# A change to a kernel

A Trainium2 kernel in Tile for eight cores. Each change is traced through the code before it is run; then its result is given, and at the end why.

## The inputs

From the reference program:

~~~python
D_MODEL = 1024
BATCH = 1
SEQ = 1024
DEPTH = 1
HEAD_DIM = 64
ATT_HEADS = 8
ATT_WIDTH = ATT_HEADS * HEAD_DIM
RWKV_HEADS = 8
RWKV_WIDTH = RWKV_HEADS * HEAD_DIM
MIX_WIDTH = ATT_WIDTH + RWKV_WIDTH
D_FF = 2816
N_DIRS = 2
DECAY_LORA = 64
ICLR_LORA = 64
GATE_LORA = 128
DILATED_PATTERNS = ((128, 1), (512, 4), (2048, 16))
ROPE_THETA = 10000.0
NORM_EPS = 1e-6
GN_EPS = 64e-5
ATT_IN = 3 * ATT_WIDTH
RWKV_IN = 3 * RWKV_WIDTH + N_DIRS * DECAY_LORA + N_DIRS * ICLR_LORA + GATE_LORA
IN_WIDTH = ATT_IN + RWKV_IN
kernel_name = "hymba_rwkv7_dilated_macaron_block"
_drawn_inputs = setup_float32
def setup_float32(seed: int = 0) -> dict:
    key = jax.random.key(0)
    keys = iter(jax.random.split(key, 40))
    def rnd(shape, scale):
        return scale * jax.random.normal(next(keys), (DEPTH,) + shape, jnp.float32)
    def gain(shape):
        return 1.0 + rnd(shape, 0.05)
    def unif(shape, lo, hi):
        return jax.random.uniform(next(keys), (DEPTH,) + shape, jnp.float32, lo, hi)
    x = jax.random.normal(next(keys), (BATCH, SEQ, D_MODEL), jnp.float32)
    return {
        "x": x,
        "ffn1_pre_g": gain((D_MODEL,)),
        "ffn1_w_gate": rnd((D_MODEL, D_FF), D_MODEL ** -0.5),
        "ffn1_w_up": rnd((D_MODEL, D_FF), D_MODEL ** -0.5),
        "ffn1_w_down": rnd((D_FF, D_MODEL), D_FF ** -0.5),
        "ffn1_post_g": gain((D_MODEL,)),
        "mix_pre_g": gain((D_MODEL,)),
        "w_in": rnd((D_MODEL, IN_WIDTH), D_MODEL ** -0.5),
        "rwkv_mu_prev": unif((RWKV_IN,), 0.0, 0.5),
        "rwkv_mu_next": unif((RWKV_IN,), 0.0, 0.5),
        "rwkv_w0": unif((N_DIRS, RWKV_WIDTH), -4.0, 1.0),
        "rwkv_w2": rnd((N_DIRS, DECAY_LORA, RWKV_WIDTH), 0.5 * DECAY_LORA ** -0.5),
        "rwkv_a0": rnd((N_DIRS, RWKV_WIDTH), 0.3),
        "rwkv_a2": rnd((N_DIRS, ICLR_LORA, RWKV_WIDTH), 0.5 * ICLR_LORA ** -0.5),
        "rwkv_g2": rnd((GATE_LORA, RWKV_WIDTH), GATE_LORA ** -0.5),
        "rwkv_k_k": 0.85 + rnd((RWKV_WIDTH,), 0.05),
        "rwkv_k_a": gain((RWKV_WIDTH,)),
        "rwkv_r_k": rnd((RWKV_HEADS, HEAD_DIM), 0.1),
        "rwkv_lnx_w": gain((RWKV_WIDTH,)),
        "rwkv_lnx_b": rnd((RWKV_WIDTH,), 0.02),
        "attn_out_g": gain((ATT_WIDTH,)),
        "w_out": rnd((MIX_WIDTH, D_MODEL), MIX_WIDTH ** -0.5),
        "mix_post_g": gain((D_MODEL,)),
        "ffn2_pre_g": gain((D_MODEL,)),
        "ffn2_w_gate": rnd((D_MODEL, D_FF), D_MODEL ** -0.5),
        "ffn2_w_up": rnd((D_MODEL, D_FF), D_MODEL ** -0.5),
        "ffn2_w_down": rnd((D_FF, D_MODEL), D_FF ** -0.5),
        "ffn2_post_g": gain((D_MODEL,)),
    }
def setup_float32(seed=0):
    import zlib
    import numpy as np
    out = dict(_drawn_inputs(seed))
    spreads = {}
    factors = {'rwkv_w2': 4.219,
     'rwkv_k_k': 123.809,
     'rwkv_k_a': 2.857,
     'rwkv_lnx_w': 3.8,
     'rwkv_lnx_b': 23.374,
     'ffn2_post_g': 3.939,
     'attn_out_g': 3.042,
     'rwkv_r_k': 4.221}
    for name, (base, spread) in spreads.items():
        noise = np.random.default_rng([zlib.crc32(name.encode()), seed]).standard_normal(out[name].shape)
        drawn = base * np.exp(spread * noise) if base else spread * noise
        out[name] = __import__('jax').numpy.asarray(drawn.astype(out[name].dtype))
    for name, factor in factors.items():
        out[name] = (out[name] * factor).astype(out[name].dtype)
    return out
def setup_inputs():
    return {k: jnp.asarray(v).astype(jnp.bfloat16) for k, v in setup_float32(0).items()}
~~~

## The kernel

This version passes the check below. Parts that the changes do not touch are left out, as marked.

~~~python
import math
import ml_dtypes
import numpy as np
import concourse.bass as bass
from concourse import mybir
from concourse.libnrt import PhysicalAddress, logical_to_physical_core_id
from concourse.replica_groups import get_dma_mask_from_physical
A = mybir.AluOpType
F = mybir.ActivationFunctionType
X = mybir.AxisListType.X
BF = mybir.dt.bfloat16
F32 = mybir.dt.float32
GRP = [list(range(8))]
D, FF, H, HD, S = 1024, 2816, 8, 64, 1024
ALL = ("core_a", "core_b", "hbm")
CW = math.exp(-0.5)
KAPPA = 1.194731830736173
def _route(arm, src, dst):
    base = arm.logical - arm.logical % 8
    ps, pd = (logical_to_physical_core_id(base + r) for r in (src, dst))
    pa = PhysicalAddress.from_phys(pd)
    return dict(pid=pa.pnc, routing_id=pa.rid, dma_engine_mask=get_dma_mask_from_physical(ps, pd))
def _engines(arm, src, dst):
    return _route(arm, src, dst)["dma_engine_mask"].bit_count()
# ... lines 25 to 75 left out
def kernel(tc, ins, outs):
    nc = tc.nc
    PE, V, ACT, G, SP = nc.tensor, nc.vector, nc.scalar, nc.gpsimd, nc.sync
# ... lines 79 to 82 left out
    EARLY = off['cos'][0]
    from contextlib import ExitStack
    with ExitStack() as top:
# ... lines 86 to 91 left out
        xs2 = wp1.tile([128, 2, D], BF, name="xs2")
# ... lines 93 to 98 left out
        con = cp.tile([128, EARLY], BF, name="con")
        ACT.dma_start(out=con[:, 0:128], in_=cdram[:, 0:128])
        def C(k):
            a, b = off[k]
            return con[:, a:b] if b <= EARLY else con2[:, a - EARLY:b - EARLY]
        mhalf = cp.tile([128, 8], F32, name="mhalf")
        G.memset(mhalf[:], -0.5)
        def gcol(name, eng=SP):
            b = cp.tile([128, 8], BF, name=name + "_gb")
            eng.dma_start(out=b[:], in_=ins[name][0].rearrange("(k p) -> p k", p=128))
            return b
        def grow(name, n=D, pool=cp):
            t = pool.tile([128, n], BF, name=name + "_gr")
            SP.dma_start(out=t[:], in_=ins[name][0:1, :].broadcast_to([128, n]))
            return t
        gp1 = gcol("ffn1_pre_g", ACT)
        gp1f = cp.tile([128, 8], F32, name="gp1f")
        G.tensor_copy(gp1f[:], gp1[:])
        yall = [cp.tile([128, 8, 64], BF, name=f"yall{i}") for i in range(2)]
        class Ordered:
            def __init__(self, eng):
                self.eng, self.last = eng, None
            def __getattr__(self, name):
                fn = getattr(self.eng, name)
                def call(*a, **k):
                    d_ = fn(*a, **k)
                    if self.last is not None:
                        tc.add_manual_dep(d_.ins, self.last.ins.name, NOSYNC, reason="in order")
                    self.last = d_
                    return d_
                return call
        SYNC = mybir.DependencyInfo(mybir.DependencyClass.Sync, mybir.DependencyReason.DATA)
        NOSYNC = mybir.DependencyInfo(mybir.DependencyClass.NoSync, mybir.DependencyReason.DATA)
        def after(d_, trig):
            tc.add_manual_dep(d_.ins, trig.ins.name, SYNC, reason="collective first")
        def gate(trig):
            g = sp.tile([1, 1], F32, name="gate_t", bufs=4)
            m = G.memset(g[:], 0.0)
            tc.add_manual_dep(m.ins, trig.ins.name, NOSYNC, reason="behind the send")
            return m
        def rstd_of(ss):
            v = sp.tile([128, 1], F32, name="rs_v", bufs=2)
            V.scalar_tensor_tensor(v[:], ss[:, 0:1], 1e-6, ss[:, 1:2], A.add, A.add)
            r = sp.tile([128, 1], F32, name="rs_r", bufs=2)
            G.tensor_tensor(r[:], v[:], mhalf[:, 0:1], A.pow)
            return r
        def warm(alloc, rhs, n):
            t = alloc()
            for _ in range(n):
                PE.matmul(t[:], C("ident"), rhs, start=True, stop=True)
        HH = [slice(0, 512), slice(512, 1024)]
        def sumsq(srcs):
            ss = sp.tile([128, 2], F32, name="ss", bufs=2)
            for i in range(2):
                junk = sp.tile([128, 512], BF, name="junk", bufs=2)
                ACT.activation(junk[:], srcs[i], F.Square, scale=1.0 / 32, accum_out=ss[:, i:i + 1])
            return ss
        variance = []
        def squares(srcs):
            ss = sp.tile([128, 4], F32, name="ss", bufs=2)
            for i, p in enumerate(srcs):
                junk = sp.tile([128, 512], BF, name="junk", bufs=2)
# ... lines 161 to 164 left out
                elif i < len(srcs) - 1:
                    a_ = sp.tile([128, 1], F32, name="ss_a", bufs=2)
                    V.tensor_tensor(a_[:], acc, ss[:, i:i + 1], A.add)
                    acc = a_[:]
                else:
                    v = sp.tile([128, 1], F32, name="rs_v", bufs=2)
                    variance.append(V.scalar_tensor_tensor(v[:], acc, 1e-6, ss[:, i:i + 1], A.add, A.add))
                    r = sp.tile([128, 1], F32, name="rs_r", bufs=2)
                    G.tensor_tensor(r[:], v[:], mhalf[:, 0:1], A.pow)
                    yield r
        def drive(gen):
            r = None
            for r in gen:
                pass
            return r
        def post(pf, gq, scale, dst):
            w = D // len(pf)
            sq, r = squares([p[:] for p in pf]), None
            for i in range(len(pf)):
                c_ = slice(w * i, w * i + w)
                next(sq)
                if i == len(pf) - 1:
                    r = drive(sq)
                d_ = V.scalar_tensor_tensor(dst[:, c_], pf[i][:], scale, gq[:, c_], A.mult, A.mult)
                if i == len(pf) - 1:
                    tc.add_manual_dep(d_.ins, variance[-1].ins.name, NOSYNC, reason="the norm first")
            return r
        def pre_T(src, alloc):
            th = [alloc(i) for i in range(2)]
            for k in range(8):
                PE.matmul(th[k // 4][:, k % 4, :], src[:, k * 128:(k + 1) * 128], C("ident"), start=(k % 4 == 0), stop=False)
            return th
        def add_T(th, pf, gq, srcf, scale, gb, gbf, h):
            pgb = sp.tile([128, D], BF, name="pgb")
            r = post(pf, gq, scale, pgb)
            rd = sp.tile([128, 128], BF, name="rd")
            V.tensor_scalar(rd[:], C("ident"), r[:], None, A.mult)
            hT = [sp.tile([128, 4, 128], BF, name=f"hT{i}") for i in range(2)]
# ... lines 203 to 209 left out
            for i in range(2):
                d_ = V.scalar_tensor_tensor(h[:, HH[i]], pgb[:, HH[i]], r[:], srcf[:, HH[i]], A.mult, A.add)
                tc.add_manual_dep(d_.ins, ev.ins.name, NOSYNC, reason="the projection first")
            rz = drive(squares([h[:, HH[i]] for i in range(2)]))
            return (lambda k: hT[k // 4][:, k % 4, :]), rz
        wi = wip.tile([128, 8, 3456], BF, name="wi")
# ... lines 216 to 220 left out
        for i, (f0, nf) in enumerate(F1):
            t = wp1.tile([128, 2, 8, nf * 128], BF, name=f"wgu{i}")
            wgu.append(t)
        wd1 = wp1.tile([128, 11, D], BF, name="wd1")
        win = ins["w_in"][0].rearrange("(k p) n -> p k n", p=128)
        prow = cp.tile([16, 128], BF, name="prow")
        G.memset(prow[:], 0.0)
        wbd = cp.tile([128, 2, 128], BF, name="wbd")
        G.memset(wbd[:], 0.0)
        w0r = cp.tile([1, 128], BF, name="w0r")
        g2s = cp.tile([128, 64], BF, name="g2s")
        lnw, lnb, ago = (cp.tile([128, 64], BF, name=n_) for n_ in ("lnw", "lnb", "ago"))
        gpm, gp2 = cp.tile([128, 8], BF, name="gpm"), cp.tile([128, 8], BF, name="gp2")
        gq1 = wp1.tile([128, D], BF, name="gq1")
        on128, on64 = cp.tile([128, 128], BF, name="on128"), cp.tile([64, 1], BF, name="on64")
        on1, onf = cp.tile([1, 128], BF, name="on1"), cp.tile([128, 128], F32, name="onf")
# ... lines 237 to 260 left out
        def load(o_, i_, n=2):
            d_ = SP.dma_start(out=o_, in_=i_)
            for _ in range(min(n, len(small))):
                a_, b_ = small.pop(0)
                SP.dma_start(out=a_, in_=b_)
            return d_
        def load_wi(a_, b_, g=None):
            d_ = load(wi[:, :, a_:b_], win[:, :, a_:b_], 3)
            if g is not None:
                after(d_, g)
# ... lines 271 to 281 left out
        fall = [wp1.tile([128, 512], BF, name=f"fall{i}") for i in range(2)]
        fmine = [wp1.tile([128, 512], BF, name=f"fmine{i}") for i in range(2)]
        h1 = sp.tile([128, D], F32, name="h1")
        with tc.psum_pool(name="f1a", bufs=1) as pfp, tc.psum_pool(name="f1b", bufs=3) as ps:
            hT2 = wp1.tile([128, 8, 2, 128], BF, name="hT2")
            for j in range(2):
                pt = ps.tile([128, 8, 128], BF, name="ptr", tag="gu")
# ... lines 289 to 297 left out
            rdf, rbc = wp1.tile([128, 2, 128], F32, name="rdf"), wp1.tile([128, 2, 128], F32, name="rbc")
            for j in range(2):
                ss = sp.tile([128, 1], F32, name="ss1", bufs=2)
                junk = wp1.tile([128, D], BF, name="junk1", bufs=2)
                ACT.activation(junk[:], xs2[:, j, :], F.Square, scale=1.0 / 32, accum_out=ss[:])
                V.tensor_scalar(ss[:], ss[:], 1e-6, None, A.add)
                r = sp.tile([128, 1], F32, name="rs_r", bufs=2)
                G.tensor_tensor(r[:], ss[:], mhalf[:, 0:1], A.pow)
                V.tensor_scalar(rdf[:, j], C("ident"), r[:], None, A.mult)
            aT = wp1.tile([128, 11, 256], BF, name="aT1")
            gus = []
            for i, (f0, nf) in enumerate(F1):
                for j in range(nf):
                    gu = ps.tile([128, 2, 256], F32, name="gu")
# ... lines 312 to 316 left out
                    if f0 + j == 1:
                        pr = pfp.tile([128, 256], F32, name="pr")
# ... lines 319 to 322 left out
                    for c, gu in gus:
                        gn = wp1.tile([128, 2, 256], F32, name="gn", bufs=2)
                        V.tensor_tensor(gn[:], gu[:], rbc[:].rearrange("p a b -> p (a b)").unsqueeze(1).broadcast_to([128, 2, 256]), A.mult)
                        sl = wp1.tile([128, 256], BF, name="sl", bufs=2)
# ... lines 327 to 329 left out
            pf2 = [[pfp.tile([128, 512], F32, name=f"pf{j}{i}") for i in range(2)] for j in range(2)]
            def down(j, hh, last=True):
                for c in range(11):
                    PE.matmul(pf2[j][hh][:], aT[:, c, 128 * j:128 * j + 128],
                              wd1[:, c, hh * 512:(hh + 1) * 512], start=(c == 0), stop=(c == 10 and last))
            with tc.collective(replica_groups=GRP, shared_outs=[f_[:] for f_ in fall], sems=1, stream="pair") as cc:
# ... lines 336 to 346 left out
                g1 = G.tensor_copy(sp.tile([1, 1], BF, name="gate_b")[:], fmine[1][0:1, 0:1])
            for hh in range(2):
                down(0, hh, False)
            th = pre_T(xs, lambda i: ps.tile([128, 4, 128], F32, name="th", tag="gu"))
# ... lines 351 to 354 left out
            dum = sp.tile([1, 1], F32, name="dum")
            ACT.activation(dum[:], fmine[0][0:1, 0:1], F.Exp, scale=0.0)
            warm(lambda: ps.tile([128, 512], F32, name="wu", tag="gu"), fall[1][:], 8)
            gpmf, gp2f = sp.tile([128, 8], F32, name="gpmf"), sp.tile([128, 8], F32, name="gp2f")
# ... lines 359 to 361 left out
            hb = sp.tile([128, D], BF, name="h1b")
            for i in range(2):
                G.tensor_copy(hb[:, HH[i]], h1[:, HH[i]])
            pcp = ps.tile([128, 16], BF, name="pcp", tag="gu")
            PE.transpose(pcp[:], prow[:], con[0:16, 0:16])
            pcol, pcb, cen = cp.tile([128, 16], F32, name="pcol"), cp.tile([128, 16], BF, name="pcb"), cp.tile([128, 5], F32, name="cen")
# ... lines 368 to 373 left out
            omka = cp.tile([128, 1], F32, name="omka")
            G.tensor_scalar(omka[:], kac, -1.0, 1.0, A.mult, A.add)
            a0h = cp.tile([128, 1], F32, name="a0h")
# ... lines 377 to 382 left out
        con2 = ex.tile([128, ncon - EARLY], BF, name="con2")
        everyR = ex2.tile([128, 8, 128], BF, name="everyR")
        everyA = ex.tile([128, 8, 324], BF, name="everyA")
        lall = ex2.tile([128, 8, 3, 130], BF, name="lall")
        mineR = wip.tile([128, 8, 128], BF, name="mineR")
        mineA = wip.tile([128, 8, 324], BF, name="mineA")
        lm = wip.tile([128, 3, 130], BF, name="lm")
        lt_ = wip.tile([128, 384], BF, name="lt_")
        qT, kT = ex.tile([128, 1024], BF, name="qT"), ex.tile([128, 1024], BF, name="kT")
# ... lines 392 to 394 left out
        HF = [slice(0, 64), slice(64, 128)]
# ... lines 396 to 400 left out
        def E(name, shape=(128, 1024), dt=BF):
            pool = ex if name in ("dv", "zv", "sgd", "prod", "AR", "be", "ka", "DC") else ex2
            return pool.tile(list(shape), dt, name=name, tag=dict(tmp="th").get(name, name))
        oPE, oV, oACT, oG = (Ordered(e_) for e_ in (nc.tensor, nc.vector, nc.scalar, nc.gpsimd))
        with tc.psum_pool(name="zps", bufs=7, reuse_waits="tile") as zp, tc.psum_pool(name="zpt", bufs=1, reuse_waits="tile") as zpt:
            ZU = lambda shape=(128, 512), dt=F32: zp.tile(list(shape), dt, name="zt")
            pcopy = lambda e_, o_, i_: e_.activation(o_, i_, F.Copy) if e_ is oACT else e_.tensor_copy(o_, i_)
            def zpart(zt, o, ks, n=512):
                for k in ks:
                    PE.matmul(zt[:, 0:n], hT(k), wi[:, k, o:o + n], start=(k == 0), stop=(k == 7))
            def zevac(zt, dst, on_act):
                z3 = zt[:].rearrange("p (c d) -> p c d", d=64)
                if on_act:
                    ACT.activation(dst, z3, F.Copy, scale=rz[:])
                else:
                    V.tensor_scalar(dst, z3, rz[:], None, A.mult)
            with tc.collective(replica_groups=GRP, shared_outs=[everyR[:], lall[:], everyA[:]], sems=3) as cc:
                r1, r2, r3 = cc.sems
                tc.no_sync_barrier()
                PE, V, ACT, G = oPE, oV, oACT, oG
# ... lines 421 to 440 left out
                zl = zpt.tile([128, 3, 128], BF, name="zl")
# ... lines 442 to 474 left out
                def taps(u, hh):
                    pk = ZU()
                    for i, j in ((0, 0), (2, 1), (1, 2)):
                        a_ = 512 * hh + (0, 2, 1)[j]
                        PE.matmul(pk[:], dkr[:, u, j], zrk[:, a_:a_ + 512], start=(j == 0), stop=(j == 2))
                    return pk
                EI, Ei, EX = E("EI"), E("Ei"), E("EX")
                kk, kka, kd, tmp = E("kk"), E("kka"), E("kd"), E("tmp")
                AR = E("AR", (128, 16, 2, 64))
# ... lines 484 to 497 left out
                HT = lambda: ex2.tile([128, 512], F32, name="ht", bufs=4)
# ... lines 499 to 526 left out
                def norm(hh):
                    q4 = slice(4 * hh, 4 * hh + 4)
                    V.tensor_tensor(rdg[:, q4], bc("ident", 4), ssm[:, q4].unsqueeze(2).broadcast_to([128, 4, 128]), A.mult)
                    pl = ZU()
                    PE.matmul(pl[:], on128[:], rdg[:, q4, :], start=True, stop=True)
                    rinv.append(pl)
# ... lines 533 to 556 left out
                DC = E("DC", (128, 16), F32)
# ... lines 558 to 573 left out
                zk = zpt.tile([128, 512], F32, name="zk2", tag="zl")
# ... lines 575 to 582 left out
                PE, V, ACT, G = nc.tensor, nc.vector, nc.scalar, nc.gpsimd
# ... lines 584 to 592 left out
        wo = pre.tile([128, 8, D], BF, name="wo_t")
# ... lines 594 to 598 left out
        def load_gu(i, pool, trig):
            f0, nf = G2[i]
            t = pool.tile([128, 2, 8, nf * 128], BF, name=f"w2gu{i}")
            for u, sr in enumerate((s2g, s2u)):
                after(SP.dma_start(out=t[:, u], in_=sr[:, :, f0 * 128:(f0 + nf) * 128]), trig)
            w2.append(t)
        NPRE = 3
        for i in range(NPRE):
            load_gu(i, pre, trig)
        PE, V, ACT, G = oPE, oV, oACT, oG
        with ExitStack() as mx:
# ... lines 610 to 614 left out
            TAG = dict(
                       lg="t2", osq="t1", WU="Nr", base="Xb", ysq="Kt", Ys="t3", oa="Bt", rdg="f", prod="f", aa="g",
)
            def B(name, shape=(128, 1024), dt=BF):
                t = TAG.get(name, name)
                return bp.tile(list(shape), dt, name=name, tag=t, bufs=2 if t in ("Tt",) else 1)
            def PA(shape=(128, 512), dt=F32):
                return pa.tile(list(shape), dt, name="pa", tag="pa")
            def PX(shape=(128, 512), dt=F32):
                return px.tile(list(shape), dt, name="px", tag="px")
            def PYR(shape):
                assert tuple(shape[1:]) == (8, 128)
                return pyr.tile([128, 8, 128], F32, name="pyr", tag="pyr")
            def mm(o, l, r, start=True, stop=True):
                PE.matmul(o, l, r, start=start, stop=stop)
            def each(fn, per, evac, only=None, alloc=None, rev=False, nb=8):
                for b in range(16 // nb) if only is None else only:
                    pw = alloc((128, nb, per))
                    for c in range(nb):
                        for dd in range(2):
                            k = b * nb + c
                            fn(pw[HF[dd], c, :], HF[dd], 15 - k if rev and dd else k)
                    evac(pw, slice(b * nb, (b + 1) * nb))
# ... lines 638 to 641 left out
            def att_max(n):
                for _ in range(n):
                    qt, hh = max_todo.pop(0)
                    if hh == 0:
                        srow[qt] = bp.tile([128, 1024], F32, name=f"s{qt}", tag="s", bufs=3)
                    s_ps = PA()
                    PE.matmul(s_ps[:], qT[:, 128 * qt:128 * qt + 128], kT[:, hs(hh)], start=True, stop=True)
                    y0 = o_b + 896 - 128 * qt + 512 * hh
                    V.tensor_tensor_reduce(srow[qt][:, hs(hh)], s_ps[:], con2[:, y0:y0 + 512], 1.0,
                                           mq[:, 0, qt:qt + 1] if hh else -1e30, A.add, A.max, mq[:, hh, qt:qt + 1])
                    if hh:
                        G.tensor_scalar(nmq[:, qt:qt + 1], mq[:, 1, qt:qt + 1], -0.125 / KAPPA, None, A.mult)
            def att_exp(qt):
                prow[qt] = bp.tile([128, 1024], BF, name=f"p{qt}", tag="p", bufs=2)
                ACT.activation(prow[qt][:], srow[qt][:], F.Exp, bias=nmq[:, qt:qt + 1], scale=0.125 / KAPPA)
            def att_tr(qt, alloc, on_act=True):
                pt = alloc((128, 1024), BF)
                for kt in range(8):
                    PE.transpose(pt[:, 128 * kt:128 * kt + 128], prow[qt][:, 128 * kt:128 * kt + 128], C("ident"))
                pT[qt] = bp.tile([128, 1024], BF, name=f"pT{qt}", tag="pT", bufs=2)
                if on_act:
                    ACT.activation(pT[qt][:], pt[:], F.Copy)
                else:
                    V.tensor_copy(pT[qt][:], pt[:])
# ... lines 666 to 671 left out
            def turn(u):
                dst = (qT, kT)[u]
                pt = PA((64, 1024), BF)
                for i in range(8):
                    PE.transpose(pt[:, 128 * i:128 * i + 128], t1[:, 128 * i + 64 * u:128 * i + 64 * u + 64], C("ident"))
                V.tensor_copy(dst[0:64, :], pt[:])
# ... lines 678 to 680 left out
            def evn(pw, s_):
                ACT.activation(Nr[:, s_, :], pw[:], F.Copy)
                G.tensor_tensor(NT[:, s_, :], Nr[:, s_, :], bc("mn", 4), A.mult)
            def f_n(b):
                each(lambda o, p, c: mm(o, ka[p, cs(c)], fl(AR[p, c])), 128, evn, [b], PA, False, 4)
            def f_v(b):
                pw = PA((128, 8, 64))
                for c in range(8):
                    for dd in range(2):
                        o = 64 * (8 * b + c)
                        mm(pw[HF[dd], c, :], zv[:, o + 1:o + 65], dv[:, 0], True, False)
                        mm(pw[HF[dd], c, :], zv[:, o + 2:o + 66], dv[:, 1], False, True)
                ACT.activation(Vt[:, 8 * b:8 * b + 8], pw[:], F.Copy)
            def tok(src, dst, dve, wide=False):
                pw = pyr.tile([128, 16, 64], BF, name="pyr", tag="pyr") if wide else PA((128, 16, 64), BF)
                for c in range(16):
                    for dd in range(2):
                        PE.transpose(pw[HF[dd], c, :], src(HF[dd], c), C("i64")[HF[dd]])
                if dve:
                    V.tensor_scalar(dst, pw[:], dve, None, A.mult)
                else:
                    ACT.activation(dst, pw[:], F.Copy)
# ... lines 703 to 708 left out
            def f_gate():
                pg_ = PX((128, 8, 64))
                for i in range(8):
                    PE.matmul(pg_[:, i, :], sgd[:, 128 * i:128 * i + 128], g2s[:], start=True, stop=True)
                ACT.activation(gate[:], pg_[:], F.Copy)
                pb_ = PX((128, 8))
                for i in range(8):
                    PE.matmul(pb_[:, i:i + 1], prod[:, 128 * i:128 * i + 128], pcb[:, 13:14], start=True, stop=True)
                V.tensor_scalar(bon[:], pb_[:], 0.5, None, A.mult)
            def base_ops():
                for e in range(2):
                    p = HF[e]
                    yield lambda p=p, e=e: G.tensor_tensor(base[p], Vt[p, e::2], bon[p].unsqueeze(2).broadcast_to([64, 8, 64]), A.mult)
                yield lambda: G.tensor_tensor(base[:], base[:], f8(lnb[:]), A.add)
                yield lambda: G.tensor_tensor(base[:], base[:], gate[:], A.mult)
                yield lambda: G.tensor_tensor(lg[:], gate[:], f8(lnw[:]), A.mult)
            X_, YR = {}, {}
            def XT(i, b):
                if (i, b) not in X_:
                    X_[i, b] = bp.tile([128, 8, 64], BF, name=f"X{i}_{b}", tag=f"X{b}", bufs=2)
                return X_[i, b]
            def YRt(i, b):
                if (i, b) not in YR:
                    YR[i, b] = bp.tile([128, 8, 2, 64], BF, name=f"YR{i}_{b}", tag=f"YR{b}", bufs=2)
                return YR[i, b]
            def f_mt(b):
                each(lambda o, p, c: mm(o, be[p, cs(c)], fl(AR[p, c])), 128,
                     lambda pw, s_: V.tensor_tensor(MT[:, s_, :], pw[:], bc("mm", 8), A.mult), [b], PYR)
            def f_x0(b):
                each(lambda o, p, c: mm(o, AR[p, c, 0, :], be[p, cs(c)]), 64,
                     lambda pw, s_: V.tensor_tensor(XT(0, b)[:], pw[:], bc("mx", 8), A.mult), [b], PX)
                V.tensor_tensor(YRt(1, b)[:, :, 1, :], MT[:, 8 * b:8 * b + 8, 0:64], bc("i64", 8), A.add)
            def radd(i, b, pr):
                V.tensor_tensor(YRt(i + 1, b)[:, :, 1, :], pr, YR[i, b][:, :, 1, :], A.add)
# ... lines 743 to 751 left out
                    def ev(pw, s_):
                        ACT.activation(YRt(i, b)[:, :, 0, :], pw[:, :, 0:64], F.Copy)
                        radd(i - 1, b, pw[:, :, 64:128])
                    each(lambda o, p, c: mm(o, xo[p, c % 8, :], fl(YR[i - 1, b][p, c % 8])), 128, ev, [b], PYR)
                else:
                    f_r(4, b)
            def f_r(i, b):
                each(lambda o, p, c: mm(o[:, 0:64], X_[i, b][p, c % 8, :], YR[i, b][p, c % 8, 1, :]), 128,
                     lambda pw, s_: radd(i, b, pw[:, :, 0:64]), [b], PYR)
            mxs, mx = mx, att_max
            def f_az1(b):
                each(lambda o, p, c: mm(o, NT[p, c, 0:64], Vt[p, c, :]), 64,
                     lambda pw, s_: ACT.activation(AZ[:, s_, 1, :], pw[:], F.Copy, scale=-1.0), [b], PX)
            WU = B("WU", (128, 16, 2, 64))
            def f_wu(b):
                def pr(o, p, c):
                    mm(o, YR[6, b][p, c % 8, 1, :], fl(AZ[p, c]))
                def ev(e):
                    def go(pw, s_):
                        o = WU[:, s_].rearrange("p c u t -> p c (u t)")
                        if e is V:
                            V.tensor_copy(o, pw[:, 0:4])
                        else:
                            ACT.activation(o, pw[:], F.Copy)
                    return go
                for k, (e, al) in enumerate(((ACT, PX), (V, lambda sh: PYR((128, 8, 128))))):
                    each(pr, 128, ev(e), [2 * b + k], al, False, 4)
            f_mt(0)
            f_x0(0)
            f_n(0)
            f_mt(1)
            f_x0(1)
            f_n(1)
            f_xy(1, 0)
            pv = PA((128, 1024), BF)
            for i in range(8):
                PE.transpose(pv[:, 128 * i:128 * i + 128], everyA[:, i, 196:324], C("ident"))
            ACT.activation(zv[0:64, 1:1025], pv[0:64], F.Copy)
            V.tensor_copy(zv[64:128, 2:1026], pv[64:128])
            f_az()
            f_xy(1, 1)
            V.tensor_tensor(v3(t1[:]), everyA[:, :, 0:128], v3(C("cos")), A.mult)
            f_xy(2, 0)
            V.tensor_tensor(t1[:], t1[:], t2[:], A.add)
            f_v(0)
            f_xy(2, 1)
            f_v(1)
            f_gate()
            f_n(2)
            turn(0)
            f_xy(3, 0)
            turn(1)
            f_n(3)
            f_xy(3, 1)
            for f in base_ops():
                f()
            mx(1)
            f_xy(4, 0)
            mx(1)
            f_xy(4, 1)
            f_bt()
            mx(1)
            f_xy(5, 0)
            f_kt()
            mx(1)
            f_xy(5, 1)
            f_az1(0)
            f_r(5, 0)
            f_az1(1)
            f_r(5, 1)
            att_exp(0)
            f_wu(0)
            f_wu(1)
            mx(1)
            PT, Q = B("PT", (128, 16, 64)), B("Q", (128, 16, 64), F32)
            def qf(o, p, c):
                mm(o, Kt[p, c, :], Vt[p, c, :], True, False)
                mm(o, Bt[p, c, :], WU[p, c, 1, :], False, True)
            def f_pt(b, alloc):
                each(lambda o, p, c: mm(o, WU[p, c, 0, :], Bt[p, c, :]), 64,
                     lambda pw, s_: ACT.activation(PT[:, s_, :], pw[:], F.Copy), [b], alloc, True)
            def f_q(b, alloc):
                each(qf, 64, lambda pw, s_: V.tensor_tensor(Q[:, s_, :], pw[:], DC[:, s_].unsqueeze(2).broadcast_to([128, 8, 64]), A.mult),
                     [b], alloc, True)
            f_pt(0, PX)
            f_q(0, PX)
            Sa, Sc = B("Sa", (128, 16, 64)), B("Sc", (128, 16, 64))
            V.tensor_copy(Sa[:, 1, :], Q[:, 0, :])
            mx(1)
            att_exp(1)
            att_tr(0, PA)
            GT = B("GT", (128, 16, 64))
            def f_gt(b):
                def gf(o, p, c):
                    mm(o, C("i64")[p], AR[p, c, 1, :], True, False)
                    mm(o, WU[p, c, 0, :], MT[p, c, 64:128], False, True)
                each(gf, 64, lambda pw, s_: ACT.activation(GT[:, s_, :], pw[:], F.Copy), [b], PTP)
            pis.close()
            pcp = mxs.enter_context(tc.psum_pool(name="pcp", bufs=1, reuse_waits="tile"))
            ptp = mxs.enter_context(tc.psum_pool(name="ptp", bufs=2, reuse_waits="tile"))
            py = mxs.enter_context(tc.psum_pool(name="py", bufs=1, reuse_waits="tile"))
            PTP = lambda shape=(128, 512), dt=F32: ptp.tile(list(shape), dt, name="ptp", tag="ptp")
            Yp = [py.tile([128, 4 - 2 * i, 64], F32, name=f"Yp{i}") for i in range(2)]
            def yout(c):
                j = c // 2
                pos = (0, j - 2) if 2 <= j < 6 else (1, int(j == 6)) if j in (1, 6) else (2, int(j == 7))
                o = Yp[pos[0]][64 * (c % 2):64 * (c % 2) + 64, pos[1], :]
                mm(o, NT[:, c, 64:128], Vt[:, c, :], True, False)
                mm(o, MT[:, c, 64:128], WU[:, c, 1, :], False, False)
                if c in (0, 15):
                    mm(o, GT[HF[c == 0], c, :], Sa[HF[c == 0], 15, :], False, True)
                else:
                    mm(o, GT[:, c, :], Sc[:, c, :], False, True)
            def spread(n):
                if n < 15:
                    e = G if n < 8 else V
                    e.tensor_copy(Sc[0:64, n, :], Sa[0:64, n, :])
                    e.tensor_copy(Sc[64:128, 15 - n, :], Sa[64:128, n, :])
            ymine = [B(f"ymine{i}", (128, 8, 64)) for i in range(2)]
            Ys, ysq, st = B("Ys", (128, 8, 64), F32), B("ysq", (128, 8, 64), F32), B("st", (128, 4, 8), F32)
            oa, osq = B("oa", (128, 8, 64), F32), B("osq", (128, 8, 64), F32)
            oa2 = B("oa2", (128, 4, 64), F32)
            rd, st2 = B("rd", (128, 8), F32), B("st2", (128, 2, 8), F32)
            b4 = lambda ap: ap.unsqueeze(2).broadcast_to([128, 4, 64])
            def group_norm(g):
                yp = Yp[g]
                q4 = (slice(0, 4), slice(4, 6), slice(6, 8))[g]
                s0, s1, s2, s3 = (st[:, i, q4] for i in range(4))
                ys, yq = Ys[:, q4], ysq[:, q4]
                bx = lambda ap: ap.unsqueeze(2).broadcast_to([128, q4.stop - q4.start, 64])
                pick = lambda t: t[:, (slice(2, 6), slice(1, 7, 5), slice(0, 8, 7))[g]]
                n_ = q4.stop - q4.start
                yield lambda: V.tensor_reduce(s0, yp[:], X, A.add)
                yield lambda: V.scalar_tensor_tensor(ys, s0.unsqueeze(2).broadcast_to([128, n_, 64]), -1.0 / 64, yp[:], A.mult, A.add)
                if g < 2:
                    def sq():
                        for k in range(n_):
                            ACT.activation(yq[:, k], ys[:, k], F.Square, accum_out=s1[:, k:k + 1])
                    yield sq
                else:
                    yield lambda: [V.tensor_tensor_reduce(yq[:, k], ys[:, k], ys[:, k], 1.0, 0.0, A.mult, A.add, s1[:, k:k + 1]) for k in range(n_)]
                both = slice(0, 4) if g == 0 else slice(4, 8)
                if g < 2:
                    yield lambda: (V.tensor_scalar(st[:, 1, both], st[:, 1, both], 1.0 / 64, 64e-5, A.mult, A.add),
                                   G.tensor_tensor(st[:, 2, both], st[:, 1, both], mhalf[:, both], A.pow))
                yield lambda: V.tensor_tensor(ys, ys, pick(lg[:]), A.mult)
                if g == 0:
                    yield lambda: [ACT.activation(ys[:, k], ys[:, k], F.Copy, scale=s2[:, k:k + 1]) for k in range(n_)]
                elif g == 1:
                    yield lambda: V.tensor_tensor(Ys[:, both], Ys[:, both], b4(st[:, 2, both]), A.mult)
                yield lambda: V.tensor_tensor(pick(ymine[1][:]), ys, pick(base[:]), A.add)
            pos_ = {}
            def att_pv(qt):
                b, j = divmod(qt, 4)
                if j == 0:
                    pos_[b] = py.tile([128, 4, 65], F32, name=f"po{b}", tag="po")
                for kt in range(8):
                    PE.matmul(pos_[b][:, j, :], pT[qt][:, 128 * kt:128 * kt + 128], everyA[:, kt, 128:193], start=(kt == 0), stop=(kt == 7))
            def att_tail(b):
                q4 = slice(4 * b, 4 * b + 4)
                s0, s1 = st2[:, 0, q4], st2[:, 1, q4]
                po = pos_[b]
                yield lambda: (V.reciprocal(rd[:, q4], po[:, :, 64]), V.tensor_tensor(oa[:, q4], po[:, :, 0:64], b4(rd[:, q4]), A.mult))
                W, od = (V, oa2[:]) if b else (G, oa[:, q4])
                gain = lambda: W.tensor_tensor(od, oa[:, q4], ago[:].unsqueeze(1).broadcast_to([128, 4, 64]), A.mult)
                if b:
                    def sq():
                        for k in range(4):
                            ACT.activation(osq[:, 4 + k], oa[:, 4 + k], F.Square, accum_out=s0[:, k:k + 1])
                    yield sq
                else:
                    yield lambda: ACT.activation(osq[:, q4], oa[:, q4], F.Square)
                    yield lambda: V.tensor_reduce(s0, osq[:, q4], X, A.add)
                yield lambda: (V.tensor_scalar(s0, s0, 1.0 / 64, 1e-6, A.mult, A.add), G.tensor_tensor(s1, s0, mhalf[:, q4], A.pow))
                yield gain
                yield lambda: W.tensor_tensor(ymine[0][:, q4], od, b4(s1), A.mult)
            small_ops = []
            T_ = lambda k, *a: lambda: att_tr(k, PTP, *a)
            E_ = lambda k: lambda: att_exp(k)
            P_ = lambda k: lambda: att_pv(k)
            M_ = lambda: mx(1)
            plan = {0: [E_(2)], 1: [M_, T_(1), M_, P_(0), lambda: f_q(1, PTP)], 2: [M_, E_(3), T_(2), P_(1), lambda: f_pt(1, PTP)], 3: [M_],
                    4: [M_, E_(4), T_(3, False), P_(2)], 5: [M_, lambda: f_gt(0)], 6: [M_, E_(5), T_(4), P_(3)], 7: [M_, lambda: f_gt(1)],
                    8: [M_, E_(6), T_(5), P_(4)], 9: [M_], 10: [E_(7), T_(6), P_(5)], 11: [], 12: [T_(7, False), P_(6)], 13: [P_(7)], 14: []}
            for i in range(15):
                if i:
                    if i < 8:
                        spread(i)
                    pc = pcp.tile([128, 64], F32, name="pc", tag="pc")
                    for p in HF:
                        mm(pc[p, :], C("i64")[p], Sa[p, i, :], True, False)
                        mm(pc[p, :], PT[p, i, :], Sa[p, i, :], False, True)
                    V.scalar_tensor_tensor(Sa[:, i + 1, :], pc[:], DC[:, i:i + 1], Q[:, i, :], A.mult, A.add)
                    if i >= 8:
                        spread(i)
                if i == 12:
                    g0, a1 = group_norm(0), att_tail(1)
                    next(g0)()
                for f in plan[i]:
                    f()
                if i == 7:
                    small_ops += att_tail(0)
                if i == 13:
                    Yp.append(PA((128, 2, 64)))
                if i >= 8:
                    yout(i)
                    yout(15 - i)
                if i == 13:
                    small_ops += [next(g0), next(g0)]
                for _ in range(2):
                    if small_ops:
                        small_ops.pop(0)()
            yout(15)
            yout(0)
            warm(PA, Sa[:, 8:16, :], 15)
            g1, g2 = group_norm(1), group_norm(2)
            for f in small_ops:
                f()
            with tc.collective(replica_groups=GRP, shared_outs=[y_[:] for y_ in yall], sems=2) as cc:
                def send(i):
                    cc.remote_dma_broadcast_einops(yall[i][:], ymine[i][:], remote_sem=cc.sems[i], rearrange="R p S f -> S p R f")
                for g in (a1, a1, g0, g0, g1, g1, g1, g2, a1, g2, g2, g1, a1, a1):
                    next(g)()
                send(0)
                for g in (g0, g1, g2, g0, g1, g1, g2):
                    next(g)()
                for g in (g0, g1, g2, a1):
                    assert next(g, None) is None
                send(1)
                trig = cc.last_trigger
                for i in range(2):
                    cc.wait_inc(cc.sems[i], 16, acquire=[yall[i][:]])
        PE, V, ACT, G = nc.tensor, nc.vector, nc.scalar, nc.gpsimd
        exs.close()
        with tc.sbuf_pool(name="wp2", bufs=1, reuse_waits="tile") as wp2:
            for i in range(NPRE, len(G2)):
                load_gu(i, wp2, trig)
            wd2 = wp2.tile([128, 22, D], BF, name="wd2")
            for hh in range(2):
                for o in range(0, 22, 11):
                    after(SP.dma_start(out=wd2[:, o:o + 11, HH[hh]], in_=s2d[:, o:o + 11, HH[hh]]), trig)
            h2 = sp.tile([128, D], F32, name="h2")
            with tc.psum_pool(name="ops", bufs=1, reuse_waits="tile") as op:
                th = pre_T(hb, lambda i: op.tile([128, 4, 128], F32, name=f"th{i}"))
                yT = []
                def arrived(i):
                    pt = op.tile([128, 4, 128], BF, name=f"pty{i}")
                    for c in range(4):
                        PE.transpose(pt[:, c, :], yall[i][:, 2 * c:2 * c + 2, :].rearrange("p a b -> p (a b)"), C("ident"))
                    t = sp.tile([128, 4, 128], BF, name=f"hT{i}")
                    if i:
                        V.tensor_copy(t[:], pt[:])
                    else:
                        ACT.activation(t[:], pt[:], F.Copy)
                    yT.append(t)
                arrived(0)
                po = [op.tile([128, 256], F32, name=f"po{i}") for i in range(4)]
                def project(i, half):
                    for c in range(4 * half, 4 * half + 4):
                        PE.matmul(po[i][:], yT[half][:, c % 4, :], wo[:, c, 256 * i:256 * i + 256], start=(c == 0), stop=(c == 7))
                for i in range(3):
                    project(i, 0)
                arrived(1)
                project(3, 0)
                for i in range(4):
                    project(i, 1)
                warm(lambda: op.tile([128, 512], F32, name="wu", tag="pty0"), wo[:, 0, 0:512], 6)
                ACT.activation(dum[:], yT[0][0:1, 0, 0:1], F.Silu, scale=0.0)
                hT, r = add_T(th, po, gqm, h1, 1.0, gp2, gp2f, h2)
            with tc.psum_pool(name="f2a", bufs=1, reuse_waits="tile") as pfp, tc.psum_pool(name="f2b", bufs=4, reuse_waits="tile") as ps:
                rdf = wp2.tile([128, 128], F32, name="rdf")
                V.tensor_scalar(rdf[:], C("ident"), r[:], None, A.mult)
                rbc = wp2.tile([128, 128], F32, name="rbc")
                aT = wp2.tile([128, 22, 128], BF, name="aT2")
                gus = []
                for i, (f0, nf) in enumerate(G2):
                    for j in range(0, nf, 2):
                        gu = ps.tile([128, 2, 2, 128], F32, name="gu")
                        first = i + j == 0
                        ks = [(k, u, jj) for u in range(2) for jj in range(2) for k in range(8)]
                        if first:
                            ks.sort()
                        for k, u, jj in ks:
                            PE.matmul(gu[:, u, jj, :], w2[i][:, u, k, (j + jj) * 128:(j + jj + 1) * 128], hT(k),
                                      start=(k == 0 and (not first or u + jj == 0)), stop=(k == 7 and (not first or u + jj == 2)))
                        gus.append((f0 + j, gu))
                        if first:
                            continue
                        if len(gus) == 2:
                            pr = ps.tile([128, 128], F32, name="pr", tag="gu")
                            PE.matmul(pr[:], onf[:], rdf[:], start=True, stop=True)
                            V.tensor_copy(rbc[:], pr[:])
                        for c, gu in gus:
                            gn = wp2.tile([128, 2, 2, 128], F32, name="gn", bufs=2)
                            V.tensor_tensor(gn[:], gu[:], rbc[:].unsqueeze(1).unsqueeze(1).broadcast_to([128, 2, 2, 128]), A.mult)
                            sl = wp2.tile([128, 2, 128], BF, name="sl2", bufs=2)
                            ACT.activation(sl[:], gn[:, 0], F.Silu)
                            G.tensor_tensor(aT[:, c:c + 2, :], sl[:], gn[:, 1], A.mult)
                        gus = []
                pf = [pfp.tile([128, 256], F32, name=f"pf{i}") for i in range(4)]
                for i in range(4):
                    for c in range(22):
                        PE.matmul(pf[i][:], aT[:, c, :], wd2[:, c, 256 * i:256 * i + 256], start=(c == 0), stop=(c == 21))
                pgf = sp.tile([128, D], F32, name="pgf")
                r = post(pf, gq2, 0.5, pgf)
                OC = [slice(256 * i, 256 * i + 256) for i in range(4)]
                ob = [sp.tile([128, c_.stop - c_.start], BF, name=f"ob{i}") for i, c_ in enumerate(OC)]
                for i, c_ in enumerate(OC):
                    V.scalar_tensor_tensor(ob[i][:], pgf[:, c_], r[:], h2[:, c_], A.mult, A.add)
        with tc.sbuf_pool(name="fin", bufs=1) as fp:
            oall = [fp.tile([128, 8, c_.stop - c_.start], BF, name=f"oall{i}") for i, c_ in enumerate(OC)]
            with tc.collective(replica_groups=GRP, shared_outs=[o[:] for o in oall], sems=4) as cc:
                for arm in tc.SwitchCoreId([mybir.EngineType.Pool, mybir.EngineType.SP], n=128):
                    me = arm.logical % 8
                    for i in range(4):
                        cc.remote_dma(oall[i][:, me, :], ob[i][:], remote_sem=cc.sems[i], **_route(arm, me, 0))
                    if me == 0:
                        for i in range(4):
                            cc.wait_inc(cc.sems[i], sum(_engines(arm, r, 0) for r in range(8)), acquire=[oall[i][:]])
                        for i in range(4):
                            SP.dma_start(out=out[0].rearrange("(r p) n -> p r n", p=128)[:, :, OC[i]], in_=oall[i][:])
~~~

## The check

Each version is built for the chip and then run in the instruction-level simulator with its race detector on. The run must end, and the outputs must be finite and agree with the reference within bounds. A version can fail by a data race, a semaphore race, a deadlock, NaN or inf, wrong values, a read of memory that it has not written, or a refusal by the build. The simulator fills memory that was never written with NaN and refuses most reads of bytes that still belong to an earlier tile. Tile gives a tile its slot at its first write; tiles of one tag take their slots in the order in which the code first writes them, while other ready work may be reordered; a deadlock over slots is found when the kernel is built.

## Change 1, to the kernel above

~~~diff
--- before.py
+++ after.py
@@ -950,7 +950,10 @@
                 for f in plan[i]:
                     f()
                 if i == 7:
-                    small_ops += att_tail(0)
+                    a0 = att_tail(0)
+                    small_ops += [next(a0), next(a0)]
+                if i == 9:
+                    small_ops += a0
                 if i == 13:
                     Yp.append(PA((128, 2, 64)))
                 if i >= 8:
~~~

### Trace

1. Diff, in order.
 - At `i == 7`, `small_ops += att_tail(0)` becomes `a0 = att_tail(0)` plus two `next(a0)`. Buffers of the queued steps: `rd`, `oa` (tag "Bt"), `osq` (tag "t1"), and PSUM `pos_[0]` (tag "po").
 - At `i == 9`, `small_ops += a0` appends the rest. Buffers: `osq`, `st2`, `oa`, `ago`, `mhalf`, `ymine[0]`.
 - No shape, semaphore, pool or tag is altered. A Python name `a0` is new.

2. Contents of the generator for b=0, in yield order: (1) `V.reciprocal` and `V.tensor_tensor` into `oa[:, 0:4]`; (2) ACT Square into `osq`; (3) `V.tensor_reduce` into `st2[:, 0, 0:4]`; (4) `V.tensor_scalar` in place and the `G` pow into `st2[:, 1, 0:4]`; (5) `gain` on G, in place on `oa`; (6) the G multiply into `ymine[0][:, 0:4]`. That is six entries. Two `next` calls leave four, so neither `next` raises StopIteration, and the list `+=` accepts the remaining generator.

3. Draining, two per trip, by hand. Before: trip 7 ran 1,2; trip 8 ran 3,4; trip 9 ran 5,6. After: trip 7 runs 1,2; trip 8 finds an empty list; trip 9 appends four before the `for _ in range(2)` loop and runs 3,4; trip 10 runs 5,6. Trips 11 and 12 pop nothing. Trip 13 appends two from `g0` and pops both, as before. No entry is lost or run twice.

4. Does splitting the generator change what the lambdas see? `s0`, `s1`, `po`, `q4` are locals of one generator frame, set once. `W, od` are set between yields 1 and 2 and never rebound. `po = pos_[b]` is evaluated at the first `next`, in trip 7, after `P_(0)` in trip 1 made the tile. A later `att_tail(1)` has its own frame. Values are the same.

5. Could PSUM tag "po" deadlock? The `py` pool has one buffer for it. `P_(4)` in `plan[8]` allocates `pos_[1]`, and its first matmul needs `pos_[0]` released. The only reads of `pos_[0]` are in entry 1, `V.reciprocal(rd[:, q4], po[:, :, 64])` and the multiply. The Ordered wrappers fix V's order, so had entry 1 slipped past trip 8, a cycle through V work waiting for PE would be conceivable. Entry 1 still drains in trip 7, behind `P_(3)` of trip 6. The delayed entries touch no PSUM, so the slot frees as before.

6. Are SBUF slots affected? `oa` takes over "Bt" in trip 7; the last `Bt` readers are `f_q(1, PTP)` in trip 1 and `f_pt(1, PTP)` in trip 2. `osq` takes "t1" in trip 7, unchanged. `st2` and `ymine0` have tags of their own under `TAG.get(name, name)`, so a later first write displaces nobody. `Ys` and `ysq` use "t3" and "Kt", not moved.

7. Is anything overwritten while entries 3 to 6 are delayed? `osq[:, 0:4]` is next touched by no one; `a1` writes `osq[:, 4+k]` and `st2[:, :, 4:8]`, and its first `next` comes after the trip loop. `oa[:, 0:4]` is untouched in trips 8 and 9. The gap is clean.

8. Neighbours on the wrapped engines. In trip 9, V runs `spread(9)`, the last `att_max` reduce, then entries 3 and 4; the reduce waits on ACT's Square from trip 7, which waits only on V of trip 7. G runs the last `nmq` scalar, then pow. The `mx` calls number six before the loop and ten in it, covering 16 halves, so nothing from `mx` follows in trip 10. G then runs gain and the final multiply. All waits point backwards in code order, so no cycle forms. The Trainium skill's vector page warns that a same-engine read after write needs a semaphore; entry 4 still reads entry 3's output directly after it, with Tile tracking the access. Operands all start at partition 0, so the mismatched-quadrant hazard on that page has no instance.

9. Does the send still see full data? `send(0)` reads `ymine[0]`, whose columns 0:4 are written in trip 10 and 4:8 by the last of the `a1` steps before it. Both precede it in code, and the access tracking orders the broadcast behind them.

10. Does `a0` shadow something needed? After trip 7 no printed line reads another `a0`; `a0h` is a different name. A use in an omitted line cannot be checked.

11. Weighing: only the position of four small SBUF steps moves, one trip later. The riskiest access is `pos_[1]` taking the slot of `pos_[0]`, closed by entry 1 staying in trip 7 through `[next(a0), next(a0)]`. The forecast is a pass.

Verdict before the run: it passes the check (chance of passing: 96 in 100).

### Result

The version passed the check.

## Why change 1 passed

A near version deadlocked:

~~~text
concourse.bass_interp.DeadlockException: Deadlock detected!
Tile po1_2675 (needed by I-2676, InstMatmult from kernel.py::124) is waiting for a slot of tag 'po' of pool 'py' (bufs=1); all of that tag's slots are held by po0_2386.
If the tiles on a line above must be live at the same time, raise bufs= for their tag or give some of them another tag.
Core 0, ins I-2677, InstMatmult from kernel.py::124 deadlocked waiting for instruction I-2676, InstMatmult from kernel.py::124 to start in instruction I-2677
Core 0, ins I-2678, InstMatmult from kernel.py::124 deadlocked waiting for instruction I-2677, InstMatmult from kernel.py::124 to start in instruction I-2678
[cut]
~~~

From that version to this one:

~~~diff
--- before.py
+++ after.py
@@ -950,6 +950,9 @@
                 for f in plan[i]:
                     f()
+                if i == 7:
+                    a0 = att_tail(0)
+                    small_ops += [next(a0), next(a0)]
                 if i == 9:
-                    small_ops += att_tail(0)
+                    small_ops += a0
                 if i == 13:
                     Yp.append(PA((128, 2, 64)))
~~~

The fragile place is tag "po" of pool `py`, which has one buffer. `P_(3)` in trip 6 finishes filling `pos_[0]`. `P_(4)` in `plan[8]` first writes `pos_[1]`, so every reader of `pos_[0]` must be able to run before it. Those readers are the `V.reciprocal` and the `V.tensor_tensor` of the first `att_tail(0)` entry.

In the near version that entry ran in trip 9. The message names the result: `po1_2675`, needed by I-2676, waits for the slot held by `po0_2386`, and I-2677 queues behind I-2676. The message does not print how the cycle closes. Likely, `oV` puts the two reads behind trip 9's `V.scalar_tensor_tensor`, which reads `pc`; its matmuls stand behind `P_(4)` on `oPE`, and so wait for the slot themselves.

Here `small_ops += [next(a0), next(a0)]` at `i == 7` lets the same trip's `small_ops.pop(0)()` issue the reads before `plan[8]`. The four entries still delayed touch only SBUF, so they hold no "po" slot.

The deciding rule, from the message and the check's text: with `bufs=1`, the old tile's last reader must not be ordered behind the new tile's first write. That this build and simulator run passed settles nothing about a chip.

The trace in hindsight. The forecast was right. Step 5 decided it, though it only called the cycle "conceivable"; the near version's message confirms a deadlock over this slot with the readers in trip 9.

Step 7, "`osq[:, 0:4]` is next touched by no one", is false: `V.tensor_reduce(s0, osq[:, q4], X, A.add)` reads it in trip 9. Nothing else writes it in between.

Step 8, "waits only on V of trip 7", is false: `oACT` also puts the Square behind `f_gt(1)`'s copy to `GT`, which needs PE matmuls. All of that is earlier work. In the same step, "Operands all start at partition 0" fails for the named `spread(9)`, which reads `Sa[64:128, n, :]`; it has one tensor input, so the two-input hazard stays absent.

The pass settles the slot doubt. Step 10 set omitted lines aside.

To carry over. When deferred steps of a generator move across trips, find the entry that reads a one-buffer PSUM tile and check that it is issued before the next tile of that tag is first written. The entries that touch only SBUF need their own slot and overwrite check.
